# A change to a kernel

A Trainium2 kernel in Tile. Each change is traced through the code before it is run; then its result is given, and at the end why.

## The inputs

From the reference program:

~~~python
D_MODEL = 1024
BATCH = 1
SEQ = 2048
DEPTH = 1
DEC_BATCH = 1
DEC_SEQ = 64
PAST_LEN = 512
CHUNK = 64
N_ATT_HEADS = 8
HEAD_DIM = 64
D_ATT = N_ATT_HEADS * HEAD_DIM
D_SSM = D_MODEL - D_ATT
D_MIX = D_ATT + D_SSM
SSM_GROUP = 16
N_SSM_GROUPS = D_SSM // SSM_GROUP
SSM_STATE = 64
D_FF = ((8 * D_MODEL + 3 * 256 - 1) // (3 * 256)) * 256
D_IN = 3 * D_ATT + N_ATT_HEADS + D_SSM
Q_BLOCK = 128
FORGET_BIAS_INIT = 2.0
EPS = 1e-6
kernel_name = "fox_s5_hybrid_stream_step"
~~~

The reference program's inputs, by name, type and shape:

~~~text
x_prompt: float32 [1, 2048, 1024]
x_sample: float32 [1, 64, 1024]
c_prompt: float32 [1, 1024]
c_sample: float32 [1, 1024]
cache_k: float32 [1, 1, 8, 512, 64]
cache_v: float32 [1, 1, 8, 512, 64]
cache_logf: float32 [1, 1, 8, 512]
state_ssm_re: float32 [1, 1, 32, 64]
state_ssm_im: float32 [1, 1, 32, 64]
w_ada: float32 [1, 1024, 6144]
b_ada: float32 [1, 6144]
g_pre_mix: float32 [1, 1024]
g_post_mix: float32 [1, 1024]
g_pre_ffn: float32 [1, 1024]
g_post_ffn: float32 [1, 1024]
w_in: float32 [1, 1024, 2056]
b_forget: float32 [1, 8]
ssm_a_re: float32 [1, 32, 64]
ssm_a_im: float32 [1, 32, 64]
ssm_log_dt: float32 [1, 32]
ssm_b_re: float32 [1, 32, 64, 16]
ssm_b_im: float32 [1, 32, 64, 16]
ssm_c_re: float32 [1, 32, 16, 64]
ssm_c_im: float32 [1, 32, 16, 64]
ssm_d: float32 [1, 512]
w_glu: float32 [1, 512, 512]
w_out: float32 [1, 1024, 1024]
w_gate: float32 [1, 1024, 2816]
w_up: float32 [1, 1024, 2816]
w_down: float32 [1, 2816, 1024]
~~~

## The kernel

This version passes the check below. Parts that the changes do not touch are left out, as marked.

~~~python
import math
from contextlib import ExitStack
import concourse.bass as bass
import concourse.tile as tile
from concourse import mybir
from concourse._compat import with_exitstack
from concourse.masks import make_identity
F32 = mybir.dt.float32
F32R = mybir.dt.float32r
BF = mybir.dt.bfloat16
I32 = mybir.dt.int32
AF = mybir.ActivationFunctionType
OP = mybir.AluOpType
# ... lines 14 to 16 left out
D = 1024
KD = 8
NP = 2048
NS = 64
T = NP + NS
PAST = 512
H = 8
HD = 64
DA = 512
DS = 512
G = 32
P = 64
M = 16
L = 8
FF = 2816
NF = FF // 128
DIN = 2056
EPS = 1e-6
BIG = 3.0e38
# ... lines 36 to 41 stand in the diff
GC = 66
GLU0 = 24
MR = 3
HFB = 3
WV = 12
PB = 3
VF = (0,)
FILL = 1
SIDE = 3
GELU_A = 0.044715
# ... lines 52 to 55 left out
def f32(ap):
    return ap.bitcast(F32)
@with_exitstack
def hybrid_layer(ctx: ExitStack, tc: tile.TileContext, I, O):
    nc = tc.nc
    pe, dve, act, pool, sp = nc.tensor, nc.vector, nc.scalar, nc.gpsimd, nc.sync
    ctx.enter_context(nc.allow_non_contiguous_dma(reason="small strided parameter loads"))
    consts = ctx.enter_context(tc.tile_pool(name="consts", bufs=1))
    dr = ctx.enter_context(tc.tile_pool(name="scratch", bufs=1, space=DRAM))
    def scratch(name, shape):
# ... lines 66 to 72 stand in the diff
    MIX = [scratch(f"MIX{b}", [DA, n]) for b, (_, n) in enumerate(BLK)]
    X1 = scratch("X1", [T, D])
    MIXS = scratch("MIXS", [DS, T])
    HB = [[scratch(f"HB{u}_{i}", [128, 4, n]) for i in range(7)] for u, (_, n) in enumerate(UB)]
    HS = [scratch(f"HS{i}", [NF // 2, 128, UC]) for i in range(7)]
    WDT = [scratch(f"WDT{i}", [NF // 2, 128, 512]) for i in range(4)]
    WST = [scratch(f"WST{m}", [NF // 2, 128, 4, 512]) for m in range(2)]
    HMF = scratch("HMF", [128, KD, T])
    GR = scratch("GR", [2, 2, D])
    ident = consts.tile([128, 128], F32, name="ident")
# ... lines 83 to 96 left out
    def bank(use):
        i = turn.get(use, 0)
        turn[use] = i + 1
        b = plan[use][i % len(plan[use])]
        return psum.tile([128, 512], F32, name=f"bank{b}")
# ... lines 102 to 104 left out
    def split(hi, lo, x, hi_eng=pool, lo_eng=dve):
        hi_eng.tensor_scalar(hi, x, 1.0, 0.0, op0=OP.mult, op1=OP.add)
        lo_eng.tensor_sub(lo, x, f32(hi))
    def wraw(src, a, b):
        raw = raws[-1].tile([128, a, b], F32, name="raw", tag="raw", bufs=raw_bufs[-1])
        sp.dma_start(raw, src)
        return raw
    def wtile(src, a, b, lo_eng=dve):
        ring = rings[-1]
        raw = wraw(src, a, b)
# ... lines 115 to 130 left out
    sk = p1.enter_context(tc.tile_pool(name="s5k", bufs=1, reuse_waits="tile"))
# ... lines 132 to 161 left out
    def ada_vec(v, gname=None, exact=False, halves=(0, 1)):
        ada = adap[0]
        for half in halves:
            c0 = v * D + half * 512
            pm = None
            for jj in range(4):
                src = w_ada[:, 2 * jj:2 * jj + 2, c0:c0 + 512]
# ... lines 169 to 200 left out
            if v not in (2, 5):
                dst = (gs if v in (1, 4) else sh)[v // 3]
# ... lines 203 to 207 left out
    def s5_powers(sk, sa):
        n_ = [0]
        def sm(shape, dt=F32):
            n_[0] += 1
            return sa.tile(shape, dt, name=f"sm{n_[0]}")
        lr, li, ldt = sm([G, P]), sm([G, P]), sm([G, 1])
        sp.dma_start(lr, I["ssm_a_re"])
        sp.dma_start(li, I["ssm_a_im"])
        sp.dma_start(ldt, I["ssm_log_dt"].rearrange("o g -> g o"))
        def expm1(x, shape, plus=0.0):
            k = sm(shape)
            dve.tensor_scalar(k, x, 1.0 / LN2, 12582912.0, op0=OP.mult, op1=OP.add)
            dve.tensor_scalar(k, k, 12582912.0, None, op0=OP.subtract)
            dve.tensor_scalar(k, k, -126.0, 127.0, op0=OP.max, op1=OP.min)
            r = sm(shape)
            c1 = 0.693359375
            dve.scalar_tensor_tensor(r, k, -c1, x, op0=OP.mult, op1=OP.add)
            dve.scalar_tensor_tensor(r, k, c1 - LN2, r, op0=OP.mult, op1=OP.add)
            q = sm(shape)
            dve.tensor_scalar(q, r, 1.0 / math.factorial(9), None, op0=OP.mult)
            for n in range(8, 0, -1):
                dve.scalar_tensor_tensor(q, q, 1.0 / math.factorial(n), r, op0=OP.add, op1=OP.mult)
            ki = sm(shape, I32)
            dve.tensor_scalar(ki, k, 127.0, 8388608.0, op0=OP.add, op1=OP.mult)
            p2 = ki.bitcast(F32)
            dve.tensor_mul(q, q, p2)
            dve.scalar_tensor_tensor(q, p2, plus - 1.0, q, op0=OP.add, op1=OP.add)
            return q
        dt = expm1(ldt, [G, 1], 1.0)
        xr, th = sm([G, P]), sm([G, P])
        dve.tensor_scalar(xr, lr, dt, None, op0=OP.mult)
        dve.tensor_scalar(th, li, dt, None, op0=OP.mult)
        em1 = expm1(xr, [G, P])
        er = sm([G, P])
        dve.tensor_scalar(er, em1, 1.0, None, op0=OP.add)
        k = sm([G, P])
        dve.tensor_scalar(k, th, 1.0 / (2 * math.pi), 12582912.0, op0=OP.mult, op1=OP.add)
        dve.tensor_scalar(k, k, 12582912.0, None, op0=OP.subtract)
        c1, c2 = 6.28125, 2029.0 / 1048576.0
        y = sm([G, P])
        dve.scalar_tensor_tensor(y, k, -c1, th, op0=OP.mult, op1=OP.add)
        dve.scalar_tensor_tensor(y, k, -c2, y, op0=OP.mult, op1=OP.add)
        dve.scalar_tensor_tensor(y, k, -(2 * math.pi - c1 - c2), y, op0=OP.mult, op1=OP.add)
        dve.tensor_scalar(y, y, 3.1415925, -3.1415925, op0=OP.min, op1=OP.max)
        sn, s2 = sm([G, P]), sm([G, P])
        act.activation(sn, y, AF.Sin)
# ... lines 254 to 261 stand in the diff
        dve.tensor_add(nr, nr, em1)
        dve.tensor_add(nr, nr, cm1)
        dve.tensor_scalar(ar, nr, 1.0, None, op0=OP.add)
        den, t1 = sm([G, P]), sm([G, P])
        dve.tensor_mul(den, lr, lr)
        dve.tensor_mul(t1, li, li)
        dve.tensor_add(den, den, t1)
        dve.reciprocal(den, den)
        t2 = sm([G, P])
        dve.tensor_mul(t1, nr, lr)
        dve.tensor_mul(t2, ai, li)
        dve.tensor_add(t1, t1, t2)
        dve.tensor_mul(wr, t1, den)
        dve.tensor_mul(t1, ai, lr)
# ... lines 276 to 284 stand in the diff
        dve.memset(pi_[:, 0], 0.0)
# ... lines 286 to 295 stand in the diff
            dve.tensor_mul(u2[:, :n], a_im, b_im)
            dve.tensor_sub(ore, u1[:, :n], u2[:, :n])
            dve.tensor_mul(u1[:, :n], a_re, b_im)
            dve.tensor_mul(u2[:, :n], a_im, b_re)
            dve.tensor_add(oim, u1[:, :n], u2[:, :n])
        for n in (1, 2, 4):
            bre = pr[:, n:n + 1].to_broadcast([128, n, G])
# ... lines 303 to 321 stand in the diff
        for t, nm in ((br, "ssm_b_re"), (bi, "ssm_b_im")):
            for gh in range(2):
                sp.dma_start(t[gh * 64:gh * 64 + 64], I[nm].rearrange("(k a) p m -> a p k m", a=2)[gh])
        bb, cc = (sk.tile([128, 2, G // 2, M], F32, name=nm) for nm in ("bb", "cc"))
        tt = sa.tile(big, F32, name="tt")
        wr, wi = (ww[:, i, :, None].to_broadcast(big) for i in range(2))
        pool.tensor_mul(bb[:, 0], wr, br)
        pool.tensor_mul(tt, wi, bi)
        pool.tensor_sub(bb[:, 0], bb[:, 0], tt)
        pool.tensor_mul(bb[:, 1], wr, bi)
        pool.tensor_mul(tt, wi, br)
        pool.tensor_add(bb[:, 1], bb[:, 1], tt)
        for q in range(4):
            cl = sa.tile([128, 2, P], F32, name="cl")
            sp.dma_start(cl[:, 0], I["ssm_c_re"].rearrange("g m p -> (g m) p")[q * 128:(q + 1) * 128])
            sp.dma_start(cl[:, 1], I["ssm_c_im"].rearrange("g m p -> (g m) p")[q * 128:(q + 1) * 128])
            pt = bank("tp")[:, :128]
            tr(pt, cl.rearrange("c a p -> c (a p)"))
            pv = pt.rearrange("p (k a m) -> p a k m", a=2, m=M)
            for gh in range(2):
                for ri in range(2):
                    dve.tensor_copy(cc[gh * 64:gh * 64 + 64, ri, 4 * q:4 * q + 4], pv[ri * 64:ri * 64 + 64, gh])
# ... lines 344 to 379 stand in the diff
    ones8 = res1.tile([H, 512], F32, name="ones8")
    f_prev = [None]
    fill = []
    s5gen = [None]
    def filler(n=1):
        for _ in range(n):
            while fill:
                g = fill.pop(0)
                try:
                    next(g)
# ... lines 390 to 393 left out
    def tiles_of(b):
        t0, n = BLK[b]
        return list(range(t0 // 128, t0 // 128 + (n + 127) // 128))
    def col_tile(hi, lo, hm, m, chunks):
        hmh, hml = hm
        accs = [bank("mm")[:m, :cn] for _, cn in chunks]
        terms = [(hi, hmh), (hi, hml), (lo, hmh)] if lo is not None else [(hi, hmh), (hi, hml)]
        for k in range(KD):
            for q, (w, x) in enumerate(terms):
                for acc, (c0, cn) in zip(accs, chunks):
                    pe.matmul(acc, w[:, k, :], x[k][:, c0:c0 + cn], start=k == 0 and q == 0,
                              stop=k == KD - 1 and q == len(terms) - 1)
        return accs
    def p1a():
        wk = p1a_.enter_context(tc.tile_pool(name="wk1a", bufs=2, reuse_waits="tile"))
        wup = p1a_.enter_context(tc.tile_pool(name="wu", bufs=1, reuse_waits="tile"))
        sa = p1a_.enter_context(tc.tile_pool(name="s5a", bufs=1, reuse_waits="tile"))
        xs = {}
        def x_prep(b):
            for t in tiles_of(b):
                src, r = tok_rows(I["x_prompt"], I["x_sample"], t)
                xt = wk.tile([128, D], F32, name="xt")
                sp.dma_start(xt[:r], src)
                xs[t] = wk.tile([128, D], F32, name="xs", bufs=5)
# ... lines 418 to 422 left out
        def log_sigmoid(x, shape):
            def tmp(nm):
                return wk.tile([128, 5, H], F32, name=nm, bufs=1)[:shape[0], :shape[1]]
# ... lines 426 to 440 left out
        def forget(b, gall):
            t0, n = BLK[b]
# ... lines 443 to 468 left out
        def past_decay():
            prev = None
            for c0 in (256, 0):
                cl = wk.tile([H, 288], F32, name="pcl", bufs=1)
                sp.dma_start(cl[:, 1:257], I["cache_logf"][:, c0:c0 + 256])
                suf = wk.tile([H, 288], F32, name="fs", bufs=2)
# ... lines 475 to 478 left out
                dve.tensor_tensor_scan(suf[:, 255::-1], ones8[:, :256], cl[:, 256:0:-1], suf[:, 256:257],
                                       op0=OP.mult, op1=OP.add)
                prev = suf
                neg = wk.tile([H, 288], F32, name="png", bufs=1)
                dve.tensor_scalar(neg[:, :256], suf[:, 1:257], -1.0, None, op0=OP.mult)
                sp.dma_start(FS[:, c0:c0 + 256], neg[:, :256])
# ... lines 485 to 489 left out
        def hm_prep(b, hm):
            t0, n = BLK[b]
            tiles = tiles_of(b)
            for j in range(KD):
                hm[0].append(hm_tile(b, j, True))
                hm[1].append(hm_tile(b, j, False))
                hf = wk.tile([128, 576], F32, name="hf")
                pt = bank("mm")
# ... lines 498 to 500 left out
                if n > 512:
                    pt = bank("mm")
                    tr(pt[:, :64], xs[16][:64, j * 128:(j + 1) * 128])
                    act.activation(hf[:, 512:576], pt[:, :64], AF.Identity, scale=gs[0][:, j, 1:2],
                                   bias=sh[0][:, j, 1:2])
                split(hm[0][j][:, :n], hm[1][j][:, :n], hf[:, :n])
                if b < NB - 1:
                    sp.dma_start(HMF[:, j, t0:t0 + n], hf[:, :n])
                yield
        for half in range(2):
            for v, gname in ((0, None), (1, "g_pre_mix")):
                for _ in ada_vec(v, gname, True, (half,)):
                    pass
# ... lines 514 to 522 stand in the diff
        split(wg[:, :, 0:H], wg[:, :, 32:32 + H], wgr)
        sp.dma_start(bfg, I["b_forget"].rearrange("o h -> h o"))
        pool.memset(ones8, 1.0)
        wu = []
        for ui in range(4):
            c = 3 * DA + H + ui * 128
            raw = wraw(w_in[:, :, c:c + 128], KD, 128)
            hi = wup.tile([128, KD, 128], F32R, name=f"wuh{ui}")
            lo = wup.tile([128, KD, 128], F32R, name=f"wul{ui}")
            act.activation(hi, raw, AF.Copy)
# ... lines 533 to 536 left out
        for b in range(NB):
            t0, n = BLK[b]
            tiles = tiles_of(b)
            chunks = chunks_of(n)
            for _ in prep_:
# ... lines 542 to 544 left out
            if b + 1 < NB:
                for _ in x_prep(b + 1):
                    pass
                prep_ = hm_prep(b + 1, nxt)
            accs = col_tile(wg, None, hm, 64, chunks)
            gall = wk.tile([H, 576], F32, name="gx", bufs=1)
            for acc, (c0, cn) in zip(accs, chunks):
                gl = wk.tile([H, 576], F32, name="gl", bufs=1)[:, :cn]
                act.activation(gl, acc[32:32 + H], AF.Copy)
                dve.scalar_tensor_tensor(gall[:, c0:c0 + cn], acc[0:H], bfg, gl, op0=OP.add, op1=OP.add)
            fgen = forget(b, gall)
            for ui in range(4):
# ... lines 557 to 568 stand in the diff
                past_decay()
            if b + 1 < NB:
                hm = nxt
# ... lines 572 to 579 stand in the diff
        def outer(k2, n, pw_, v, sign):
            shp = [128, 2, n, M]
            o = s5.tile([128, 2, 2, L + 1, M], F32, name="oc", bufs=1)[:, :, :, :n]
            t = s5.tile([128, 2, 2, L + 1, M], F32, name="ot", bufs=1)[:, :, :, :n]
            pr, pi_ = (pw_[:, i, :, :, None].to_broadcast(shp) for i in range(2))
            vr, vi = (v[:, i, k2, None, :].to_broadcast(shp) for i in range(2))
            dve.tensor_mul(o[:, 0], pr, vr)
            dve.tensor_mul(t[:, 0], pi_, vi)
            dve.tensor_mul(o[:, 1], pr, vi)
            dve.tensor_mul(t[:, 1], pi_, vr)
            dve.tensor_sub(o[:, 0], o[:, 0], t[:, 0])
            if sign > 0:
                dve.tensor_add(o[:, 1], o[:, 1], t[:, 1])
            else:
                dve.scalar_tensor_tensor(o[:, 1], o[:, 1], -1.0, t[:, 1], op0=OP.mult, op1=OP.subtract)
            return o
        def asplit(hi, lo, v):
            act.activation(hi, v, AF.Copy)
            dve.tensor_sub(lo, v, f32(hi))
        pair = {}
        def front(u, st):
# ... lines 601 to 607 stand in the diff
            ur = pair["ur"][:, 4 * (u % 2):4 * (u % 2) + 4]
            ba = outer(k2, L, pw[:, :, k2, L - 1::-1], bb, 1)
            pt = bank("s5p")
            for ri in range(2):
                for gp in range(2):
                    n = 2 * ri + gp
                    tr(pt[:, n * 128:(n + 1) * 128], ba[:, ri, gp].rearrange("p s m -> p (s m)"))
            bh = s5.tile([128, 4, 128], F32R, name="bh")
            bl = s5.tile([128, 4, 128], F32R, name="bl")
# ... lines 617 to 635 stand in the diff
            cl = s5.tile([128, 2, 2, 128], F32R, name="cl", bufs=2)
            for ri in range(2):
                asplit(ch[:, ri], cl[:, ri], ca[:, ri, :, 1:, :].rearrange("p g t m -> p g (t m)"))
            tz = s5.tile([128, 2, 4, 128], F32R, name="tz", bufs=2)
            khl = s5.tile([M, 2, 4, 256], F32R, name="khl")
            pool.memset(f32(khl[:, :, :, 0:128]), 0.0)
            kk = s5.tile([M, 4, 128], F32, name="kk")
            for gh in range(2):
                r = slice(gh * 64, gh * 64 + 64)
                pool.tensor_copy(bz[r, :, :, gh * 32:gh * 32 + M], bb[r, :, k2, :])
            pk = bank("s5p")[:64, :256].rearrange("p (g n) -> p g n", g=2)
            for gp in range(2):
                for ri in range(2):
                    pe.matmul(pk[:, gp], bz[:, ri, gp, :],
                              ca[:, ri, gp, 0:L, :].rearrange("p t m -> p (t m)"), start=ri == 0, stop=ri == 1)
            for gh in range(2):
                act.activation(kk[:, gh::2], pk[gh * 32:gh * 32 + M], AF.Copy)
            for g in range(4):
                dve.scalar_tensor_tensor(kk[:, g, 0:M], ident[:M, :M], dcol[:, g0 + g:g0 + g + 1], kk[:, g, 0:M],
                                         op0=OP.mult, op1=OP.add)
            asplit(khl[:, 0, :, 128:], khl[:, 1, :, 128:], kk)
# ... lines 657 to 662 stand in the diff
            g0, k0 = 4 * u, 2 * u
# ... lines 664 to 711 stand in the diff
            zt = pair["zt"]
# ... lines 713 to 719 stand in the diff
                for ri in range(2):
# ... lines 721 to 731 stand in the diff
                                 zt[s * M:(s + 1) * M])
            yield
        st = {}
        yield from front(0, st)
# ... lines 736 to 744 stand in the diff
        for i in range(4):
            tr(pt[:G // 2, i * 128:(i + 1) * 128], fin[:, i // 2, i % 2])
        act.activation(fo.rearrange("k a p -> k (a p)"), pt[:G // 2], AF.Copy)
        for i, nm in enumerate(("re_prompt", "im_prompt", "re_sample", "im_sample")):
            sp.dma_start(O["new_ssm_" + nm].rearrange("(k a) p -> k (a p)", a=2), fo[:, i])
    def qkv(wk, b, hm):
        t0, n = BLK[b]
        tiles = tiles_of(b)
        chunks = chunks_of(n)
        if hm is None:
            hm = ([], [])
            for j in range(KD):
                hf = wk.tile([128, 576], F32, name="hf", tag="kr")
                sp.dma_start(hf[:, :n], HMF[:, j, t0:t0 + n])
                hm[0].append(hmp.tile([128, 576], F32R, name="hmh"))
                hm[1].append(hmp.tile([128, 576], F32R, name="hml"))
                act.activation(hm[0][j][:, :n], hf[:, :n], AF.Copy)
                dve.tensor_sub(hm[1][j][:, :n], hf[:, :n], f32(hm[0][j][:, :n]))
        def v_out(t, acc):
            r = 128 if t < 16 else 64
            vr = wk.tile([128, H, HD], F32, name="vr", bufs=1)
            act.activation(vr[:r].rearrange("p h d -> p (h d)"), acc, AF.Copy)
            vs = wk.tile([128, H, 2, HD], F32R, name="vs", bufs=1)
            act.activation(vs[:r, :, 0, :], acc.rearrange("p (h d) -> p h d", h=H), AF.Copy)
# ... lines 769 to 774 left out
        def qk_tiles():
            for ctile in (0, 4, 1, 5, 2, 6, 3, 7):
# ... lines 777 to 780 left out
                hl = wk.tile([128, 2, 576], F32R, name="hl")
                kr = wk.tile([128, 576], F32, name="kr", tag="kr") if is_k else None
                sc = 1.0 if is_k else -0.125
                for acc, (c0, cn) in zip(accs, chunks):
                    s = slice(c0, c0 + cn)
# ... lines 786 to 789 left out
                dst = (KHL if is_k else QHL)[ctile % 4]
# ... lines 791 to 807 left out
        def v_tiles():
            filler(FILL + (b < 3))
            accs = {t: bank("mm") for t in tiles}
            for kk in range(4):
                hi, lo = wtile(w_in[:, 2 * kk:2 * kk + 2, 2 * DA:3 * DA], 2, 512)
                for kj in range(2):
                    k = 2 * kk + kj
                    for t in tiles:
                        q = t * 128 - t0
                        r = 128 if t < 16 else 64
                        xh, xl = hm[0][k][:, q:q + r], hm[1][k][:, q:q + r]
# ... lines 819 to 830 left out
    hm3, pw, vecs, scan = p1a()
    p1a_.close()
    with ExitStack() as p1b:
        wkb = p1b.enter_context(tc.tile_pool(name="wk1b", bufs=2, reuse_waits="tile"))
        s5 = p1b.enter_context(tc.tile_pool(name="s5u", bufs=1, reuse_waits="tile"))
# ... lines 836 to 875 left out
    def glu():
# ... lines 877 to 882 left out
        for b in range(nb):
# ... lines 884 to 894 left out
            for o in range(4):
# ... lines 896 to 902 left out
                for hf in range(2):
                    ps = bank("pt")[:, :4 * GC]
# ... lines 905 to 934 left out
    at = p2.enter_context(tc.tile_pool(name="att", bufs=2, reuse_waits="tile"))
# ... lines 936 to 939 left out
    def scores(h, qb, st, rows):
# ... lines 941 to 951 left out
        sp.dma_start(fb, bass.AP(tensor=FP.tensor, offset=FP[h, cs].offset, ap=[[0, 128], [1, 512]]))
# ... lines 953 to 956 left out
        for i in range(4):
# ... lines 958 to 962 left out
            for c0 in range(0, nk, 512):
                cn = min(512, nk - c0)
                ps = bank("qk")
                for s0 in range(0, cn, 512):
                    kb = (c0 + s0) // 512
                    sn = min(512, cn - s0)
# ... lines 969 to 981 left out
            for c0 in range(0, nk, 1024):
                cn = min(1024, nk - c0)
# ... lines 984 to 993 left out
    def values(h, qb, st, rows):
# ... lines 995 to 998 left out
        for kt in range(nkt):
# ... lines 1000 to 1008 left out
            c0 = d * 128
# ... lines 1010 to 1021 left out
            c0 = min(c0, 256)
# ... lines 1023 to 1033 left out
    def sample_head(h):
# ... lines 1035 to 1038 left out
        src = I["cache_k"][h].rearrange("(t p) d -> p t d", p=128)
# ... lines 1040 to 1059 left out
        sp.dma_start(fb, bass.AP(tensor=FS.tensor, offset=FS[h].offset, ap=[[0, 64], [1, NK]]))
        row = fb
        mx = None
        for part, (c0, cn) in enumerate(((0, 288), (288, 288))):
            ps = bank("qk")
# ... lines 1065 to 1084 left out
        pr = at.tile([128, 5, NS], F32, name="spr", bufs=1)
# ... lines 1086 to 1108 left out
        for _ in ys:
            pass
        for _ in xs:
            pass
    def mix_half(mp, t, half, bufs, mr=None, th_=None, tl_=None):
        r = 128 if t < 16 else 64
        b, q = (t // 4, t % 4 * 128) if t < 16 else (3, 512)
        src = MIX[b][:, q:q + r] if half == 0 else MIXS[:, t * 128:t * 128 + r]
# ... lines 1117 to 1122 left out
        if t == 16:
            tl_ = None
            dst = th_[:, :, 64:128]
        else:
            tl_ = tl_ if mp is None else mp.tile([128, 4, 128], F32R, name="ml", bufs=bufs)
            dst = tl_
# ... lines 1129 to 1133 left out
    for _ in range(GLU0):
# ... lines 1135 to 1144 left out
            side.append(wo_half(wop2, 1, lambda: wop2.tile([128, D], F32, name="wr", bufs=2), pool))
# ... lines 1146 to 1151 left out
    m_in = wop2.tile([128, D], F32, name="wr", bufs=2)
    m_hl = wop2.tile([128, 2, 4, 128], F32R, name="wr", bufs=2)
    mix0 = mix_half(None, OT[0], 1, 1, m_in[:, :512].rearrange("p (k t) -> p k t", k=4), m_hl[:, 0], m_hl[:, 1])
    for g in (*side, pend):
        for _ in g:
# ... lines 1157 to 1170 left out
    wk = p3.enter_context(tc.tile_pool(name="wk3", bufs=2, reuse_waits="tile"))
    sml = p3.enter_context(tc.tile_pool(name="sml3", bufs=8, reuse_waits="tile"))
    wop1 = p3.enter_context(tc.tile_pool(name="wout1", bufs=1, reuse_waits="tile"))
# ... lines 1174 to 1179 left out
    def out_half(t, half, parts, accs):
        th_, tl_ = parts
        for k in range(4):
            oh, ol = wo[4 * half + k]
            for dh in range(2):
                ds = slice(dh * 512, (dh + 1) * 512)
                last = half == 0 and k == 3
# ... lines 1187 to 1191 left out
    def out_norm(t, accs):
# ... lines 1193 to 1195 left out
        src, _ = tok_rows(I["x_prompt"], I["x_sample"], t)
        sp.dma_start(xt[:r], src)
        ss2 = sml.tile([128, 2], F32, name="ss2")
        sq = wk.tile([128, D], BF, name="sq", bufs=1)
# ... lines 1200 to 1253 left out
    def prep(u, i, lo_eng, pool_):
# ... lines 1255 to 1257 left out
        bh, bl = (b[:, :, :n] for b in blk[i])
# ... lines 1259 to 1267 left out
    def weight_sums(fp, raws_):
        src, work = [], []
# ... lines 1270 to 1291 left out
    def weight(i, m, fp):
        v = wsp[0].tile([128, 4, 128], F32, name="wv")
        f0 = fp * 256
        if i in (0, 2, 5):
            k0, f = ((0, f0), (4, f0), (4, f0 + 128))[(0, 2, 5).index(i)]
# ... lines 1297 to 1313 left out
    for _ in wo_half(wop1, 0, lambda: wk.tile([128, D], F32, name="xt"), dve):
        pass
    sp.dma_start(g1, bass.AP(tensor=GR.tensor, offset=GR[0, 0].offset, ap=[[0, 128], [1, D]]))
    pre, late = [], None
    parts[OT[0], 0] = mix_half(mp, OT[0], 0, 3)
    for i, t in enumerate(OT):
        if i + 1 < len(OT):
            t2 = OT[i + 1]
# ... lines 1322 to 1344 left out
    for n_, (wh, wl) in enumerate(pre):
        bh, bl = blk[n_ // 2]
        acc = bank("up")[:, :384]
# ... lines 1348 to 1370 left out
    def ffn_pair(u, fp, after, src_w):
        c0, n = UB[u]
# ... lines 1373 to 1376 left out
        for i, role in enumerate("ababcbc"):
            bh, bl = (b[:, :, :n] for b in blk[i])
# ... lines 1379 to 1431 left out
    for u in range(3):
        for fp in range(NF // 2):
            if u and fp % 2 == u - 1:
                down_sums(fp)
            if u == 2 and fp == NF // 2 - 2:
                graw = g8_tile()
                for j in range(2):
                    gr = g8.tile([128, 2048], F32R, name="g8")
                    wr, hr = (graw[:, (2 * j + k) * 512:(2 * j + k + 1) * 512] for k in range(2))
# ... lines 1441 to 1468 left out
    wdp = p5.enter_context(tc.tile_pool(name="wd", bufs=6, reuse_waits="tile"))
    hdp = p5.enter_context(tc.tile_pool(name="hd", bufs=6, reuse_waits="tile"))
    op_ = p5.enter_context(tc.tile_pool(name="o5", bufs=1, reuse_waits="tile"))
    wk = p5.enter_context(tc.tile_pool(name="wk5", bufs=1, reuse_waits="tile"))
# ... lines 1473 to 1481 left out
    for grp in range(2):
        pairs = PAIRS[4 * grp:4 * grp + 4] + ([((0,), (1,))] if grp else [])
        c0, w_ = (0, 512) if grp == 0 else (512, 544)
# ... lines 1485 to 1490 left out
        for i in range(7):
            accs = [bank("up") if len(pairs) < 5 or p < 4 else bank("up")[:64] for p in range(len(pairs))]
            for j in range(NF // 2):
                if pre_d:
                    wh, wl, hh, hl = pre_d.pop(0)
                else:
                    wr = wdp.tile([128, 512], F32, name="wr")
# ... lines 1498 to 1520 left out
            for p, (acc, (ta, tb)) in enumerate(zip(accs, pairs)):
# ... lines 1522 to 1543 left out
                for t, last in ((tb, 5), (ta, 6)):
                    if i != last:
                        continue
                    src, dst, gv, r = rows_of(t)
# ... lines 1548 to 1550 left out
                    sq = wk.tile([128, D], BF, name="sq", bufs=1)
# ... lines 1552 to 1578 left out
def kernel(**inputs):
# ... lines 1580 to 1583 left out
    arrays, I, O = {}, {}, {}
    for name, shape in _IN.items():
        a = np.ascontiguousarray(inputs[name]).reshape(shape)
        arrays[f"in_{name}"] = a
        I[name] = nc.dram_tensor(f"in_{name}", shape, F32, kind="ExternalInput").ap()
    for name, (shape, _) in _OUT.items():
        O[name] = nc.dram_tensor(f"out_{name}", shape, F32, kind="ExternalOutput").ap()
# ... lines 1591 to 1594 left out
~~~

## The check

Each version is built for the chip and then run in the instruction-level simulator with its race detector on. The run must end, and the outputs must be finite and agree with the reference within bounds. A version can fail by a data race, a semaphore race, a deadlock, NaN or inf, wrong values, a read of memory that it has not written, or a refusal by the build. The simulator fills memory that was never written with NaN and refuses most reads of bytes that still belong to an earlier tile. Tile gives a tile its slot at its first write; tiles of one tag take their slots in the order in which the code first writes them, while other ready work may be reordered; a deadlock over slots is found when the kernel is built.

## Change 1, to the kernel above

~~~diff
--- before.py
+++ after.py
@@ -36,6 +36,10 @@
 NB = 4
 BLK = [(0, 512), (512, 512), (1024, 512), (1536, 576)]
 CH = T // L
+CP = NP // L
+CW = CH + 2
+TI = 16
+TN = TI + 1
 UB = [(0, 384), (384, 384), (768, 288)]
 UC = T // 2
 OT = (0, 3, 1, 4, 2, 5, 6, 9, 7, 10, 8, 11, 12, 14, 13, 15, 16)
@@ -66,7 +70,7 @@
         return dr.tile(shape, F32, name=name)
     QHL, KHL = ([scratch(f"{n}{i}", [2, 128, T]) for i in range(4)] for n in ("QHL", "KHL"))
     VHL = scratch("VHL", [17, 128, H, 2, HD])
-    US = scratch("US", [DS, L, CH])
+    US = scratch("US", [DS, L, CW])
     ZS = scratch("ZS", [DS, L, CH])
     FP = scratch("FP", [H, NP])
     FS = scratch("FS", [H, PAST + NS])
@@ -254,8 +258,8 @@
         act.activation(s2, y, AF.Sin, scale=0.5)
         cm1 = sm([G, P])
         dve.scalar_tensor_tensor(cm1, s2, -2.0, s2, op0=OP.mult, op1=OP.mult)
-        q4 = sm([G, 4, 2, P])
-        ar, ai, wr, wi = (q4[:, n, 0, :] for n in range(4))
+        q4 = sm([G, 7, 2, P])
+        ar, ai, wr, wi, tr8, ti8, er8 = (q4[:, n, 0, :] for n in range(7))
         nr = sm([G, P])
         dve.tensor_mul(ai, er, sn)
         dve.tensor_mul(nr, em1, cm1)
@@ -276,9 +280,25 @@
         dve.tensor_mul(t2, nr, li)
         dve.tensor_sub(t1, t1, t2)
         dve.tensor_mul(wi, t1, den)
+        dve.tensor_scalar(cm1, cm1, 1.0, None, op0=OP.add)
+        for n in range(3):
+            dve.tensor_mul(t1, sn, sn)
+            dve.scalar_tensor_tensor(t2, cm1, 2.0, sn, op0=OP.mult, op1=OP.mult)
+            dve.tensor_mul(cm1, cm1, cm1)
+            dve.tensor_sub(cm1, cm1, t1)
+            sn, t2 = t2, sn
+        dve.tensor_mul(t1, cm1, cm1)
+        dve.tensor_mul(t2, sn, sn)
+        dve.tensor_add(t1, t1, t2)
+        dve.tensor_scalar(t1, t1, -0.5, 1.5, op0=OP.mult, op1=OP.add)
+        dve.tensor_mul(tr8, cm1, t1)
+        dve.tensor_mul(ti8, sn, t1)
+        dve.tensor_mul(t1, er, er)
+        dve.tensor_mul(t1, t1, t1)
+        dve.tensor_mul(er8, t1, t1)
         dve.tensor_copy(q4[:, :, 1, :], q4[:, :, 0, :])
-        pq = bank("tp")[:, :4 * G].rearrange("p (n g) -> p n g", g=G)
-        for n in range(4):
+        pq = bank("tp")[:, :7 * G].rearrange("p (n g) -> p n g", g=G)
+        for n in range(7):
             tr(pq[:, n, :], q4[:, n].rearrange("g a p -> g (a p)"))
         pr, pi_ = sm([128, 9, G]), sm([128, 9, G])
         dve.memset(pr[:, 0], 1.0)
@@ -286,10 +306,15 @@
         dve.tensor_copy(pr[:, 1], pq[:, 0])
         dve.tensor_copy(pi_[:, 1], pq[:, 1])
         ww = sk.tile([128, 2, G // 2], F32, name="ww")
+        r8 = sk.tile([128, G // 2], F32, name="r8")
+        rt = sk.tile([128, 2, G // 2, TN], F32, name="rt")
         for gh in range(2):
             r = slice(gh * 64, gh * 64 + 64)
             dve.tensor_copy(ww[r, 0], pq[r, 2, gh::2])
             dve.tensor_copy(ww[r, 1], pq[r, 3, gh::2])
+            dve.tensor_copy(rt[r, 0, :, 1], pq[r, 4, gh::2])
+            dve.tensor_copy(rt[r, 1, :, 1], pq[r, 5, gh::2])
+            dve.tensor_copy(r8[r], pq[r, 6, gh::2])
         u1, u2 = sm([128, 4, G]), sm([128, 4, G])
         def cmul(ore, oim, a_re, a_im, b_re, b_im, n):
             dve.tensor_mul(u1[:, :n], a_re, b_re)
@@ -303,19 +328,13 @@
             bim = pi_[:, n:n + 1].to_broadcast([128, n, G])
             cmul(pr[:, n + 1:2 * n + 1], pi_[:, n + 1:2 * n + 1], pr[:, 1:n + 1], pi_[:, 1:n + 1],
                  bre, bim, n)
-        hs = sm([128, 2, 8, G])
-        dve.tensor_copy(hs[:, 0, 0], pr[:, 8])
-        dve.tensor_copy(hs[:, 1, 0], pi_[:, 8])
-        for n in range(7):
-            cmul(hs[:, 0, n + 1:n + 2], hs[:, 1, n + 1:n + 2], hs[:, 0, n:n + 1], hs[:, 1, n:n + 1],
-                 hs[:, 0, n:n + 1], hs[:, 1, n:n + 1], 1)
         pw = sk.tile([128, 2, G // 2, L + 1], F32, name="pw")
         for gh in range(2):
             r = slice(gh * 64, gh * 64 + 64)
             for j in range(L + 1):
                 dve.tensor_copy(pw[r, 0, :, j], pr[r, j, gh::2])
                 dve.tensor_copy(pw[r, 1, :, j], pi_[r, j, gh::2])
-        return ww, hs, pw
+        return ww, (r8, rt), pw
     def s5_vectors(sk, sa, ww):
         big = [128, G // 2, M]
         br, bi = (sa.tile(big, F32, name=nm) for nm in ("b_re", "b_im"))
@@ -344,36 +363,41 @@
         dcol = sk.tile([M, G], F32, name="dcol")
         sp.dma_start(dcol, I["ssm_d"].rearrange("o (g m) -> m (o g)", m=M))
         return bb, cc, dcol
-    def s5_scan_powers(sk, sa, hs_pow):
-        a8r = sk.tile([128, 8, G // 2], F32, name="a8r")
-        a8i = sk.tile([128, 2, 8, G // 2], F32, name="a8i")
-        p8r = sk.tile([128, G // 2, 8], F32, name="p8r")
-        p8i = sk.tile([128, G // 2, 2, 8], F32, name="p8i")
+    def s5_rotations(sk, sa, rt):
+        ru = sk.tile([128, 2, G // 2, TN], F32, name="ru")
         h0t = sk.tile([128, 2, G // 2], F32, name="h0t")
         for gh in range(2):
-            r = slice(gh * 64, gh * 64 + 64)
-            gsl = slice(gh, G, 2)
-            dve.tensor_copy(a8r[r], hs_pow[r, 0, :, gsl])
-            dve.tensor_scalar(a8i[r, 0], hs_pow[r, 1, :, gsl], -1.0, None, op0=OP.mult)
-            dve.tensor_copy(a8i[r, 1], hs_pow[r, 1, :, gsl])
             for k, nm in enumerate(("state_ssm_re", "state_ssm_im")):
-                sp.dma_start(h0t[r, k], I[nm].rearrange("(k a) p -> a p k", a=2)[gh])
-        dve.tensor_copy(p8r[:, :, 0], a8r[:, 0])
-        dve.tensor_copy(p8i[:, :, 1, 0], a8i[:, 1, 0])
-        t1 = sa.tile([128, G // 2, 4], F32, name="pt1")
-        t2 = sa.tile([128, G // 2, 4], F32, name="pt2")
-        for n in (1, 2, 4):
-            bre = p8r[:, :, n - 1:n].to_broadcast([128, G // 2, n])
-            bim = p8i[:, :, 1, n - 1:n].to_broadcast([128, G // 2, n])
-            xr, xi = p8r[:, :, 0:n], p8i[:, :, 1, 0:n]
-            dve.tensor_mul(t1[:, :, :n], xr, bre)
-            dve.tensor_mul(t2[:, :, :n], xi, bim)
-            dve.tensor_sub(p8r[:, :, n:2 * n], t1[:, :, :n], t2[:, :, :n])
-            dve.tensor_mul(t1[:, :, :n], xr, bim)
-            dve.tensor_mul(t2[:, :, :n], xi, bre)
-            dve.tensor_add(p8i[:, :, 1, n:2 * n], t1[:, :, :n], t2[:, :, :n])
-        dve.tensor_scalar(p8i[:, :, 0, :], p8i[:, :, 1, :], -1.0, None, op0=OP.mult)
-        return a8r, a8i, p8r, p8i, h0t
+                sp.dma_start(h0t[gh * 64:gh * 64 + 64, k], I[nm].rearrange("(k a) p -> a p k", a=2)[gh])
+        t1 = sa.tile([128, G // 2, TN], F32, name="pt1")
+        t2 = sa.tile([128, G // 2, TN], F32, name="pt2")
+        def powers(t):
+            dve.memset(t[:, 0, :, 0], 1.0)
+            dve.memset(t[:, 1, :, 0], 0.0)
+            for n in (1, 2, 4, 8):
+                bre, bim = (t[:, i, :, n:n + 1].to_broadcast([128, G // 2, n]) for i in range(2))
+                xr, xi = (t[:, i, :, 1:n + 1] for i in range(2))
+                a, b_ = t1[:, :, :n], t2[:, :, :n]
+                dve.tensor_mul(a, xr, bre)
+                dve.tensor_mul(b_, xi, bim)
+                dve.tensor_sub(t[:, 0, :, n + 1:2 * n + 1], a, b_)
+                dve.tensor_mul(a, xr, bim)
+                dve.tensor_mul(b_, xi, bre)
+                dve.tensor_add(t[:, 1, :, n + 1:2 * n + 1], a, b_)
+                yield
+            dve.tensor_mul(t1, t[:, 0], t[:, 0])
+            dve.tensor_mul(t2, t[:, 1], t[:, 1])
+            dve.tensor_add(t1, t1, t2)
+            dve.tensor_scalar(t1, t1, -0.5, 1.5, op0=OP.mult, op1=OP.add)
+            for i in range(2):
+                dve.tensor_mul(t[:, i], t[:, i], t1)
+            yield
+        def make():
+            yield from powers(rt)
+            for i in range(2):
+                dve.tensor_copy(ru[:, i, :, 1], rt[:, i, :, TI])
+            yield from powers(ru)
+        return ru, h0t, make()
     w_in = I["w_in"].rearrange("(j p) n -> p j n", p=128)
     wg = res1.tile([128, KD, 64], F32R, name="wg")
     bfg = res1.tile([H, 1], F32, name="bfg")
@@ -514,9 +538,10 @@
             if half == 0:
                 for _ in x_prep(0):
                     pass
-                ww, hs_pow, pw = s5_powers(sk, sa)
+                ww, (r8, rt), pw = s5_powers(sk, sa)
                 vecs = s5_vectors(sk, sa, ww)
-                scan = s5_scan_powers(sk, sa, hs_pow)
+                ru, h0t, rots = s5_rotations(sk, sa, rt)
+                scan = (r8, rt, ru, h0t)
         pool.memset(f32(wg), 0.0)
         wgr = wk.tile([128, KD, H], F32, name="wgr", bufs=1)
         sp.dma_start(wgr, w_in[:, :, 3 * DA:3 * DA + H])
@@ -557,12 +582,23 @@
                 next(fgen, None)
                 for _ in range((0, 1, 2, 2)[ui]):
                     next(prep_, None)
+                if b in (1, 2):
+                    for _ in range(2):
+                        next(rots, None)
                 hi, lo = wu[ui]
                 accs = col_tile(hi, lo, hm, 128, chunks)
-                ut = wk.tile([128, L, 72], F32, name="ut")
+                nu = n // L + (2 if n > 512 else 0)
+                ut = wk.tile([128, L, 74], F32, name="ut")
+                if n > 512:
+                    pool.memset(ut[:, :, 64:66], 0.0)
                 for acc, (c0, cn) in zip(accs, chunks):
-                    act.activation(ut[:, :, c0 // L:(c0 + cn) // L], acc.rearrange("p (c s) -> p s c", s=L), AF.Copy)
-                sp.dma_start(US[ui * 128:(ui + 1) * 128, :, t0 // L:(t0 + n) // L], ut[:, :, :n // L])
+                    av = acc.rearrange("p (c s) -> p s c", s=L)
+                    u0, u1 = c0 // L, (c0 + cn) // L
+                    um = min(u1, 64)
+                    act.activation(ut[:, :, u0:um], av[:, :, :um - u0], AF.Copy)
+                    if u1 > um:
+                        act.activation(ut[:, :, um + 2:u1 + 2], av[:, :, um - u0:], AF.Copy)
+                sp.dma_start(US[ui * 128:(ui + 1) * 128, :, t0 // L:t0 // L + nu], ut[:, :, :nu])
             for _ in fgen:
                 pass
             if b == 0:
@@ -572,8 +608,7 @@
         return hm, pw, vecs, scan
     def s5_units(s5, pw, vecs, scan):
         bb, cc, dcol = vecs
-        a8r, a8i, p8r, p8i, h0t = scan
-        SC = CH // 8
+        r8, rt, ru, h0t = scan
         fin = s5.tile([128, 2, 2, G // 2], F32, name="fin")
         bz = s5.tile([128, 2, 2, 64], F32, name="bz")
         pool.memset(bz, 0.0)
@@ -601,7 +636,7 @@
             g0 = 4 * u
             k2 = slice(2 * u, 2 * u + 2)
             if u % 2 == 0:
-                pair["ur"] = s5.tile([128, 8, CH], F32, name="ur")
+                pair["ur"] = s5.tile([128, 8, CW], F32, name="ur")
                 for s in range(L):
                     sp.dma_start(pair["ur"][s * M:(s + 1) * M],
                                  US.rearrange("(g m) s c -> s m g c", m=M)[s, :, g0:g0 + 8, :])
@@ -617,19 +652,9 @@
             for ri in range(2):
                 w = slice(ri * 64, ri * 64 + 64)
                 asplit(bh[:, :, w], bl[:, :, w], pt[:, ri * 256:ri * 256 + 256].rearrange("p (g n) -> p g n", g=4))
-            uh = s5.tile([128, 4, CH], F32R, name="uh", bufs=2)
-            ul = s5.tile([128, 4, CH], F32R, name="ul", bufs=2)
+            uh = s5.tile([128, 4, CW], F32R, name="uh", bufs=2)
+            ul = s5.tile([128, 4, CW], F32R, name="ul", bufs=2)
             asplit(uh, ul, ur)
-            yield
-            x = s5.tile([128, 2, 2, 1 + CH], F32, name="sx", bufs=2)
-            for g in range(4):
-                gp, gh = divmod(g, 2)
-                ps = bank("s5p")[:, :CH]
-                pe.matmul(ps, bh[:, g], uh[:, g], start=True, stop=False)
-                pe.matmul(ps, bh[:, g], ul[:, g], start=False, stop=False)
-                pe.matmul(ps, bl[:, g], uh[:, g], start=False, stop=True)
-                for ri in range(2):
-                    act.activation(x[gh * 64:gh * 64 + 64, ri, gp, 1:], ps[ri * 64:ri * 64 + 64], AF.Copy)
             yield
             ca = outer(k2, L + 1, pw[:, :, k2], cc, -1)
             ch = s5.tile([128, 2, 2, 128], F32R, name="ch", bufs=2)
@@ -657,6 +682,16 @@
             for t in range(L):
                 w = slice(128 - M * t, 256 - M * t)
                 sp.dma_start(f32(tz[t * M:(t + 1) * M]), f32(khl[:, :, :, w]))
+            yield
+            x = s5.tile([128, 2, 2, 1 + CW], F32, name="sx")
+            for g in range(4):
+                gp, gh = divmod(g, 2)
+                ps = bank("s5p")[:, :CW]
+                pe.matmul(ps, bh[:, g], uh[:, g], start=True, stop=False)
+                pe.matmul(ps, bh[:, g], ul[:, g], start=False, stop=False)
+                pe.matmul(ps, bl[:, g], uh[:, g], start=False, stop=True)
+                for ri in range(2):
+                    act.activation(x[gh * 64:gh * 64 + 64, ri, gp, 1:], ps[ri * 64:ri * 64 + 64], AF.Copy)
             st[u] = (ch, cl, tz, uh, ul, x)
             yield
         def back(u, st):
@@ -664,48 +699,47 @@
             k2 = slice(k0, k0 + 2)
             ch, cl, tz, uh, ul, x = st.pop(u)
             xd = x[:, :, :, 1:]
-            xv = xd.rearrange("p r g (c i) -> p r g c i", i=8)
-            cm = s5.tile([128, 2, 2, 2, SC], F32, name="cm")
-            def cmac(dst, src, src_sw, kpow, n):
-                shp = [128, 2, 2, n]
-                a, b_ = cm[:, 0, :, :, :n], cm[:, 1, :, :, :n]
-                pool.tensor_mul(a, src, a8r[:, None, kpow, k2, None].to_broadcast(shp))
-                pool.tensor_mul(b_, src_sw, a8i[:, :, kpow, k2, None].to_broadcast(shp))
-                pool.tensor_add(a, a, b_)
-                pool.tensor_add(dst, dst, a)
-            for i in range(1, 8):
-                cmac(xv[:, :, :, :, i], xv[:, :, :, :, i - 1], xv[:, ::-1, :, :, i - 1], 0, SC)
-            yield
-            e = s5.tile([128, 2, 2, SC], F32, name="se")
-            pool.memset(e[:, :, :, 0], 0.0)
-            pool.tensor_copy(e[:, :, :, 1:SC - 1], xv[:, :, :, 0:SC - 2, 7])
-            pool.tensor_copy(e[:, :, :, SC - 1], h0t[:, :, k2])
-            for st_ in range(5):
-                d = 1 << st_
-                n = SC - 2 - d
-                cmac(e[:, :, :, 1 + d:SC - 1], e[:, :, :, 1:SC - 1 - d], e[:, ::-1, :, 1:SC - 1 - d], 3 + st_, n)
-            yield
-            shp = [128, SC, 8]
-            tt = s5.tile([128, 2, 2, CH], F32, name="stt")
+            shp = [128, 2, TN, TI]
+            tab = [s5.tile([128, 2, TN * TI], F32, name=nm) for nm in ("tc", "ts")]
+            tv = [t.rearrange("p g (c i) -> p g c i", i=TI) for t in tab]
+            tm = s5.tile([128, 2, 2, L + 1, M], F32, name="ot", bufs=1)
+            tm = tm.rearrange("p a b c d -> p (a b c d)")[:, :2 * TN * TI].rearrange("p (g c i) -> p g c i", g=2, i=TI)
+            cr, ci = (ru[:, i, k2, :, None].to_broadcast(shp) for i in range(2))
+            fr_, fi = (rt[:, i, k2, None, :TI].to_broadcast(shp) for i in range(2))
+            pool.tensor_mul(tv[0], cr, fr_)
+            pool.tensor_mul(tm, ci, fi)
+            pool.tensor_sub(tv[0], tv[0], tm)
+            pool.tensor_mul(tv[1], cr, fi)
+            pool.tensor_mul(tm, ci, fr_)
+            pool.tensor_add(tv[1], tv[1], tm)
+            for t in tab:
+                pool.tensor_copy(t[:, :, CP + 2:CW + 1], t[:, :, 0:CH - CP + 1])
+            pool.memset(x[:, :, :, 0], 0.0)
+            pool.tensor_copy(x[:, :, :, CP + 2], h0t[:, :, k2])
+            shp = [128, 2, 2, CW]
+            tcb, tsb = (t[:, None, :, 1:CW + 1].to_broadcast(shp) for t in tab)
+            def rotate(eng, back):
+                m = s5.tile([128, 2, 2, CW], F32, name="stt")
+                eng.tensor_mul(m, xd[:, ::-1], tsb)
+                eng.tensor_mul(xd, xd, tcb)
+                (eng.tensor_sub if back else eng.tensor_add)(xd[:, 0], xd[:, 0], m[:, 0])
+                (eng.tensor_add if back else eng.tensor_sub)(xd[:, 1], xd[:, 1], m[:, 1])
+            rotate(pool, False)
             for ri in range(2):
                 for gp in range(2):
-                    k = k0 + gp
-                    a = tt[:, 0, gp].rearrange("p (c i) -> p c i", i=8)
-                    b_ = tt[:, 1, gp].rearrange("p (c i) -> p c i", i=8)
-                    pool.tensor_mul(a, e[:, ri, gp, :, None].to_broadcast(shp), p8r[:, k:k + 1, :].to_broadcast(shp))
-                    pool.tensor_mul(b_, e[:, 1 - ri, gp, :, None].to_broadcast(shp),
-                                   p8i[:, k:k + 1, ri, :].to_broadcast(shp))
-                dve.tensor_add(tt[:, 0], tt[:, 0], tt[:, 1])
-                dve.tensor_add(xd[:, ri], xd[:, ri], tt[:, 0])
-            last = NP // L
-            pool.tensor_copy(fin[:, 0, :, k2], x[:, :, :, last])
-            pool.tensor_copy(fin[:, 1, :, k2], x[:, :, :, CH])
-            pool.memset(x[:, :, :, 0], 0.0)
-            pool.tensor_copy(x[:, :, :, last], h0t[:, :, k2])
-            xh = s5.tile([128, 2, 2, CH], F32R, name="xh", tag="stt")
-            xl = s5.tile([128, 2, 2, CH], F32R, name="xl")
+                    a = r8[:, k0 + gp:k0 + gp + 1]
+                    for c0, cn, init in ((1, CP, 0.0), (CP + 3, CH - CP, x[:, ri, gp, CP + 2:CP + 3])):
+                        v = x[:, ri, gp, c0:c0 + cn]
+                        dve.tensor_tensor_scan(v, a.to_broadcast([128, cn]), v, init, op0=OP.mult, op1=OP.add)
+            yield
+            rotate(dve, True)
+            pool.tensor_copy(fin[:, 0, :, k2], x[:, :, :, CP])
+            pool.tensor_copy(fin[:, 1, :, k2], x[:, :, :, CW])
+            xh = s5.tile([128, 2, 2, CW], F32R, name="xh", tag="stt")
+            xl = s5.tile([128, 2, 2, CW], F32R, name="xl")
             for ri in range(2):
-                asplit(xh[:, ri], xl[:, ri], x[:, ri, :, :CH])
+                asplit(xh[:, ri], xl[:, ri], x[:, ri, :, :CW])
+            yield
             yield
             if u % 2 == 0:
                 pair["zt"] = s5.tile([128, 8, CH], F32, name="zt")
@@ -713,7 +747,7 @@
             for g in range(4):
                 gp, gh = divmod(g, 2)
                 r = slice(gh * 64, gh * 64 + 64)
-                ps = bank("s5p")[:, :CH]
+                ps = bank("s5p")[:, :CW]
                 pe.matmul(ps, tz[:, 0, g], uh[:, g], start=True, stop=False)
                 pe.matmul(ps, tz[:, 0, g], ul[:, g], start=False, stop=False)
                 pe.matmul(ps, tz[:, 1, g], uh[:, g], start=False, stop=False)
@@ -721,11 +755,13 @@
                     pe.matmul(ps, ch[r, ri, gp], xh[r, ri, gp], start=False, stop=False)
                     pe.matmul(ps, ch[r, ri, gp], xl[r, ri, gp], start=False, stop=False)
                     pe.matmul(ps, cl[r, ri, gp], xh[r, ri, gp], start=False, stop=ri == 1)
-                sq = s5.tile([128, CH], F32, name="sq")
+                sq = s5.tile([128, CW], F32, name="sq")
                 act.activation(sq, ps, AF.Square, scale=math.sqrt(GELU_A))
                 dve.scalar_tensor_tensor(sq, sq, 1.0, ps, op0=OP.add, op1=OP.mult)
                 act.activation(sq, sq, AF.Tanh, scale=GELU_B)
-                dve.scalar_tensor_tensor(zt[:, 4 * (u % 2) + g], sq, 1.0, ps, op0=OP.add, op1=OP.mult)
+                for c0, cn, w in ((0, CP, 0), (CP, CH - CP, 2)):
+                    dve.scalar_tensor_tensor(zt[:, 4 * (u % 2) + g, c0:c0 + cn], sq[:, c0 + w:c0 + w + cn], 1.0,
+                                             ps[:, c0 + w:c0 + w + cn], op0=OP.add, op1=OP.mult)
             if u % 2:
                 for s in range(L):
                     sp.dma_start(ZS.rearrange("(g m) s c -> s m g c", m=M)[s, :, g0 - 4:g0 + 4, :],
@@ -736,9 +772,11 @@
         for u in range(8):
             bk = back(u, st)
             fr = front(u + 1, st) if u < 7 else iter(())
-            for _ in range(4):
-                next(bk, None)
-                next(fr, None)
+            for i in range(4):
+                if i != 2:
+                    next(bk, None)
+                if i < 3:
+                    next(fr, None)
                 yield
         fo = s5.tile([G // 2, 4, 128], F32, name="fo", tag="zt")
         pt = bank("s5p")
~~~

### Trace

1. The diff, hunk by hunk.
- Constants: `CP`=256, `CW`=266, `TI`=16 and `TN`=17, with `CH` = 2112/8 = 264.
- `US` widens from 264 to 266 columns.
- `s5_powers`: `q4` has 7 planes, `pq` has 7*32 = 224 PSUM columns, `r8` and `rt` are new in pool `s5k`, and `hs` is gone.
- `s5_rotations` replaces `s5_scan_powers`: `ru` and `h0t` in `s5k`, `pt1`/`pt2` in `s5a`, and a generator `make()`.
- `p1a`: two `next(rots, None)` calls per `ui` for b = 1, 2. `ut` grows to 74 columns with a zeroed gap 64:66, and the `US` store is `nu` wide.
- `front`: `ur`, `uh`, `ul` are 266 wide. The block that makes `x` moves behind the `tz` DMAs, and `sx` drops to one buffer.
- `back`: tables `tc`/`ts` (272 columns), scratch under tag `ot`, `rotate`, `tensor_tensor_scan`, `xh`/`xl` at 266, and a `yield` added directly above the kept one, with the two old yields before it replaced by one after the scans.
- Output part: `ps` and `sq` are 266 wide, and `zt` is written in two pieces.
- Driver: `bk` is advanced when `i != 2`, `fr` when `i < 3`.

2. Powers in `s5_powers`. `cm1` holds cos-1 and `tensor_scalar(cm1, cm1, 1.0, ...)` makes it cos. Each of three trips forms `t2 = 2*cos*sin`, then cos² - `t1` with `t1 = sin²`, and swaps the names, so the angle goes times 2, 4, 8. `er8` is er squared three times. The old `cm1` is read by `nr` earlier in program order. `pq` needs 224*4 = 896 bytes, within one 2 KiB bank. Do `r8` and `rt[..., 1]` have writers? The `gh` loop writes both 64-partition halves from planes 4, 5 and 6. This closes.

3. `powers(rt)`. Entry 0 is set by the memsets and entry 1 by the copies above. n = 1, 2, 4, 8 fill 2, 3:5, 5:9, 9:17, which is all 17 entries. The normalisation then reads a full tile. `ru[..., 1]` is copied from `rt[..., 16]` before `powers(ru)`. Each call has 5 yields, 10 in all. Available nexts: b = 1 and b = 2, 4 `ui` each, 2 calls, so 16. All arithmetic is emitted inside `p1a`, before `p1a_.close()`. This closes.

4. The `US` columns. For b = 0..2, `nu` = 64 and the stores cover 0:64, 64:128, 128:192. For b = 3, `nu` = 72+2 = 74 and the store covers 192:266. The gap `ut` 64:66 becomes `US` 256:258, zeros. Could the first activation get an empty slice? With chunks (0,288),(288,288), u0/u1 are 0/36 and 36/72, `um` = 36 then 64, and the second chunk writes 36:64 and 66:74. With (0,512),(512,64), the second chunk would have `um - u0` = 0. `chunks_of` is left out, so this stays open and carries no verdict.

5. Space. `s5k`: `a8r`, `a8i`, `p8r`, `p8i` take 512+1024+512+1024 = 3072 bytes away, and `r8`, `rt`, `ru` add 64+2176+2176 = 4416, a growth of 1344. `s5u` loses one `sx` (over 4 KB), `cm` and `se`, and gains 4352 for `tc` and `ts`, so it shrinks. The total cannot be formed from the printed lines, and the growth is small.

6. Tables and the scan in `back`. `tv[c, i]` = ru[c]*rt[i] = w^(16c+i), indices 0..271. The copy puts 0:9 at 258:267, nine each side. Column k of `x` uses table k. `tm` needs 2*272 = 544 floats out of 2*2*9*16 = 576. `rotate(pool, False)` gives xr*c + xi*s and xi*c - xr*s, the conjugate product, and `back=True` reverses it. Does the sequence boundary hold? Prompt states are `x` 1..256. Column 258 is `h0t` with table value w^0 = 1. The second scan starts at 259, length 8, with initial `x[..., 258:259]`. It ends at 266 = `CW`, which `fin[:, 1]` reads. `x[..., 0]` has its memset and column 257 comes from the zero padding. GpSimd touches SBUF only here. The values are right.

7. `sx` in a single buffer. `front(u+1)` first writes the new `x` in its third segment. `back(u)` reads the old one last in `asplit(xh[:, ri], xl[:, ri], x[:, ri, :, :CW])`. The driver calls at i = 0, 1 emit both `back` segments before `front`'s third at i = 2. The slot is therefore released by instructions earlier in the code. No slot cycle follows here.

8. Generator counts for `front`. The yields stand after `asplit(uh, ul, ur)`, after the `tz` DMAs and after `st[u] = ...`. Three nexts (i = 0, 1, 2) reach the third, with `st[u+1]` filled. This closes.

9. Generator counts for `back`. The old yields stood after the `cmac` loop, after the five `st_` steps, before `if u % 2 == 0: pair["zt"]`, and at the end: four, met by four nexts. The new body has: Y1 after the scans; then `rotate(dve, True)`, `fin`, `xh`, `xl` and the added `yield` = Y2; the kept `yield` directly below = Y3; then `pair["zt"]`, the matmuls, GELU and the `ZS` store; then Y4. Is the doubled yield real? The hunk header says 47 new lines, and counting the printed new side through `pair["zt"]` gives 47 only with both yields. It is real.

10. Driver calls on `bk` for u = 0: i = 0 reaches Y1, i = 1 reaches Y2, i = 2 is skipped by `if i != 2`, i = 3 resumes at Y2 and stops at Y3 with nothing emitted. The loop ends and `bk` is rebound to `back(1, st)`. The suspended generator never gets a fourth next. For u = 4 the count is the same. For u = 7, `fr` is `iter(())`, `bk` again gets three calls, and then `fo` follows. No printed line drains `bk`. The output part is thus emitted for none of the eight units.

11. What that leaves undone. `pair["zt"]` is never created, so `fo` alone uses tag `zt`. The only printed writer of `ZS` is `sp.dma_start(ZS.rearrange(...)[s, :, g0 - 4:g0 + 4, :], zt[...])`, inside the unreached part. `ZS` is the S5 output scratch that the GLU stage must turn into `MIXS`, which `mix_half` reads for half 1. The exact read in `glu` is left out, but the printed kernel gives `ZS` no other role. `new_ssm_*` comes from `fin`, which is still written, so the recurrent state outputs would be right.

12. Weighing. The riskiest-looking arithmetic (tables, scan, single `sx`) closes. The certain fault, on every schedule, is the missing fourth advance of `back`: `ZS` is never written while its consumer remains. The first thing met should be a read of DRAM scratch without any write. If that read were let through, the NaN fill would spread to the outputs, which makes NaN the second possibility. The empty-slice question in step 4 stays unproved. The forecast is failure by a read of unwritten memory.

Verdict before the run: it reads memory that it has not written, or goes out of bounds (chance of passing: 4 in 100).

### Result

The version produced NaN or inf.

~~~text
NonfiniteError: ZS_70 has 135168 nan elements, 100%
~~~

## Trying a fix

Step 10 found this: `back` stops at the doubled `yield`, so its `ZS` store is never emitted. The message's `ZS_70`, 100% NaN, is that scratch. Its 135168 elements equal 512*264, one eighth of `[DS, L, CH]`. Removing the added `yield` fits three advances.

~~~diff
--- before.py
+++ after.py
@@ -740,5 +740,4 @@
             for ri in range(2):
                 asplit(xh[:, ri], xl[:, ri], x[:, ri, :, :CW])
-            yield
             yield
             if u % 2 == 0:
~~~

Calls at i = 0, 1 and 3 now reach the scans, the `xh`/`xl` split and the end of the output part, so every odd unit stores its `ZS` rows. `front` still writes the single `sx` after its last reader in code order. `xh`, `xl`, `tc` and `ts` are used before the next `back` writes them. The newly emitted 266-wide output part and the left-out `glu` could still hide a fault, but the column arithmetic closes. Chance of passing: 92 in 100.

The patched version passed the check.

The pass confirms that three calls suffice once one of the adjacent `yield` lines is gone, and that the output part then emitted hides no second fault the check finds; the patched version was not run on a chip. The patch cures the fault, adds no ordering, and gives up nothing of the change but the added `yield`. The driver is another place to mend: without `if i != 2`, `back` would get four calls for its four `yield` statements, and the fourth would emit the output part (not run). That `glu` reads `ZS` still rests on left-out lines.

## Why change 1 failed

The deciding rule is plain Python: a generator's body is emitted only as far as its driver resumes it, and rebinding `bk` drops the rest without an error. Before the change, four calls of `next(bk, None)` met four `yield` statements, so each unit reached its last line. A chip would be harmed too, since the stores are absent from the program and `ZS` would hold whatever was there (not run).

The trace in hindsight. The forecast was right in cause: steps 9 and 10 decided it, and they hold. The recounts hold too: 7*32 = 224 columns, 10 yields against 16 calls, 4416 - 3072 = 1344 bytes, 544 of 576 floats. Step 12 and the verdict put a failure by a read of unwritten memory first and NaN as "the second possibility"; that ranking missed, since the run failed as NaN. Step 11 rested on left-out `glu` lines; the message shows that the missing values of `ZS` were met, but not by which line. Step 4 rested on the left-out `chunks_of`; the patched version keeps those lines and passed, so its doubt is settled for the simulator.

To carry over. When a change moves, adds or removes a `yield` in a generator that a driver advances a fixed number of times, or changes that number, count the calls against the yields for one whole unit and check that the last call passes the final store, since an abandoned generator drops its remaining instructions silently.
